# A change to a kernel

A Trainium2 kernel in Tile for eight cores. Each change is traced through the code before it is run; then its result is given, and at the end why.

## The inputs

From the reference program:

~~~python
D_MODEL = 1024
BATCH = 1
SEQ = 256
DEPTH = 2
CHUNK = 64
N_PREV_CHUNKS = 8
BAND = (N_PREV_CHUNKS + 1) * CHUNK
BAND_PAD = N_PREV_CHUNKS * CHUNK
D_CONV = D_MODEL // 2
D_ATT = D_MODEL - D_CONV
D_MIX = D_CONV + D_ATT
HEAD_DIM = 64
N_HEADS = D_ATT // HEAD_DIM
CONV_WIDTH = 31
MAX_REL = 128
N_REL = 2 * MAX_REL + 1
D_IN_COLS = 2 * D_CONV + 3 * D_ATT
D_FF_DENSE = 2816
N_EXPERTS = 8
TOP_K = 2
D_FF_EXPERT = 3584
N_DENSE = (DEPTH + 1) // 2
N_MOE = DEPTH // 2
EPS = 1e-6
NEG_INF = -1e30
kernel_name = "hybrid_conformer_chunkattn_moe_adaln"
_drawn_inputs = setup_float32
def setup_float32(seed: int = 0) -> dict:
    key = jax.random.key(0)
    ks = jax.random.split(key, 24)
    f32 = jnp.float32
    def nrm(k, shape, scale):
        return jax.random.normal(k, shape, f32) * scale
    return {
        "x": nrm(ks[0], (BATCH, SEQ, D_MODEL), 1.0),
        "c": nrm(ks[1], (BATCH, D_MODEL), 1.0),
        "w_ada": nrm(ks[2], (DEPTH, D_MODEL, 6 * D_MODEL), 0.5 * D_MODEL ** -0.5),
        "b_ada": nrm(ks[3], (DEPTH, 6 * D_MODEL), 0.02),
        "norm_mix_g": 1.0 + nrm(ks[4], (DEPTH, D_MODEL), 0.02),
        "norm_ffn_g": 1.0 + nrm(ks[5], (DEPTH, D_MODEL), 0.02),
        "w_in": nrm(ks[6], (DEPTH, D_MODEL, D_IN_COLS), D_MODEL ** -0.5),
        "w_out": nrm(ks[7], (DEPTH, D_MIX, D_MODEL), D_MIX ** -0.5),
        "conv_w": nrm(ks[8], (DEPTH, CONV_WIDTH, 1, D_CONV), CONV_WIDTH ** -0.5),
        "conv_b": nrm(ks[9], (DEPTH, D_CONV), 0.02),
        "conv_ln_g": 1.0 + nrm(ks[10], (DEPTH, D_CONV), 0.02),
        "conv_ln_b": nrm(ks[11], (DEPTH, D_CONV), 0.02),
        "q_norm_g": 1.0 + nrm(ks[12], (DEPTH, HEAD_DIM), 0.02),
        "k_norm_g": 1.0 + nrm(ks[13], (DEPTH, HEAD_DIM), 0.02),
        "rel_bias": nrm(ks[14], (DEPTH, N_HEADS, N_REL), 0.5),
        "ffn_w_gate": nrm(ks[15], (N_DENSE, D_MODEL, D_FF_DENSE), D_MODEL ** -0.5),
        "ffn_w_up": nrm(ks[16], (N_DENSE, D_MODEL, D_FF_DENSE), D_MODEL ** -0.5),
        "ffn_w_down": nrm(ks[17], (N_DENSE, D_FF_DENSE, D_MODEL), D_FF_DENSE ** -0.5),
        "moe_w_router": nrm(ks[18], (N_MOE, D_MODEL, N_EXPERTS), D_MODEL ** -0.5),
        "moe_b_router": nrm(ks[19], (N_MOE, N_EXPERTS), 0.01),
        "moe_w_gate": nrm(ks[20], (N_MOE, N_EXPERTS, D_MODEL, D_FF_EXPERT), D_MODEL ** -0.5),
        "moe_w_up": nrm(ks[21], (N_MOE, N_EXPERTS, D_MODEL, D_FF_EXPERT), D_MODEL ** -0.5),
        "moe_w_down": nrm(ks[22], (N_MOE, N_EXPERTS, D_FF_EXPERT, D_MODEL), D_FF_EXPERT ** -0.5),
    }
def setup_float32(seed=0):
    import zlib
    import numpy as np
    out = dict(_drawn_inputs(seed))
    spreads = {}
    factors = {'norm_mix_g': 8.0,
     'norm_ffn_g': 2.881,
     'conv_b': 4.939,
     'conv_ln_g': 5.16,
     'conv_ln_b': 8.0,
     'q_norm_g': 8.0,
     'k_norm_g': 8.0,
     'moe_b_router': 3.891}
    for name, (base, spread) in spreads.items():
        noise = np.random.default_rng([zlib.crc32(name.encode()), seed]).standard_normal(out[name].shape)
        drawn = base * np.exp(spread * noise) if base else spread * noise
        out[name] = __import__('jax').numpy.asarray(drawn.astype(out[name].dtype))
    for name, factor in factors.items():
        out[name] = (out[name] * factor).astype(out[name].dtype)
    return out
def setup_inputs():
    return {k: jnp.asarray(v).astype(jnp.bfloat16) for k, v in setup_float32(0).items()}
~~~

## The kernel

This version passes the check below. Parts that the changes do not touch are left out, as marked.

~~~python
from concourse import mybir
import concourse.bass as bass
BF = mybir.dt.bfloat16
FH = mybir.dt.float16
F32 = mybir.dt.float32
ACTF = mybir.ActivationFunctionType
ALU = mybir.AluOpType
AX = mybir.AxisListType
CORES = ("core_a", "core_b", "hbm")
G = [list(range(8))]
EPS = 1e-6
C = 112
FB = 512
NB = 7
NA = 3
def input_shard_spec():
    return {
        "c": (None, CORES),
        "w_ada": (None, CORES, None),
        "conv_w": (None, None, None, CORES),
        "conv_b": (None, CORES),
        "conv_ln_g": (None, CORES),
        "conv_ln_b": (None, CORES),
        "rel_bias": (None, CORES, None),
        "ffn_w_gate": (None, None, CORES),
        "ffn_w_up": (None, None, CORES),
        "ffn_w_down": (None, CORES, None),
        "moe_w_gate": (None, CORES, None, None),
        "moe_w_up": (None, CORES, None, None),
        "moe_w_down": (None, CORES, None, None),
    }
def kernel(tc, ins, outs):
    nc = tc.nc
    V, A, T, P, SP = nc.vector, nc.scalar, nc.tensor, nc.gpsimd, nc.sync
    from contextlib import ExitStack
    with ExitStack() as es:
        pool = es.enter_context(tc.sbuf_pool(name="main", bufs=1))
        moe = es.enter_context(tc.sbuf_pool(name="moe", bufs=1))
        pp = es.enter_context(tc.psum_pool(name="ps", bufs=1))
        dpool = es.enter_context(tc.tile_pool(name="dr", bufs=1, space=bass.MemoryType.DRAM))
        early_cm = tc.sbuf_pool(name="early", bufs=1)
        early = early_cm.__enter__()
        def mk(p, shape, dt, name, **kw):
            return p.tile(shape, dt, name=name, **kw)
        def mm(n=512):
            return pp.tile([128, n], F32, name="mm", tag="mm", bufs=4)
        def sm(shape, dt=F32):
            return pp.tile(shape, dt, name="sm", tag="sm", bufs=2)
        es.enter_context(tc.manual_schedule(engines={mybir.EngineType.PE, mybir.EngineType.DVE, mybir.EngineType.Activation}))
        c_t = mk(pool, [128, 1], BF, "c_t")
        A.dma_start(out=c_t[:], in_=ins["c"].rearrange("o p -> p o"))
        A.preload_act_table_set("natural_log_exp_and_others")
        adat = [mk(moe, sh, BF, f"ada{i}", tag=tg, bufs=NA) for i, (sh, tg) in enumerate((([128, 8, FB], "moe_w_gate"), ([128, 8, FB], "moe_w_up"), ([128, 4, 1024], "wd")))]
        adaf = [t[:].rearrange("p a b -> p (a b)") for t in adat]
        def ada(l, j):
            i = l * 6 + j
            return adaf[i // 4][:, (i % 4) * 1024:(i % 4) * 1024 + 1024]
        wq = []
        def wdma(out, in_, depth=3):
            d = SP.dma_start(out=out, in_=in_)
            if len(wq) >= depth:
                tc.add_manual_dep(d.ins, wq[-depth], mybir.DependencyInfo(mybir.DependencyClass.Sync, mybir.DependencyReason.DATA), reason="pace")
            wq.append(d.ins.name)
            return d
        SP.dma_start(out=adaf[0][:, 0:2048], in_=ins["w_ada"][0, :, 0:2048])
        x_sb = mk(early, [128, 2, 1024], BF, "x_sb", tag="xs4", bufs=1)
# ... lines 67 to 70 left out
        A.dma_start(out=gn[:, 0], in_=ins["norm_mix_g"].rearrange("l (p k) -> p l k", k=8))
        A.dma_start(out=b_ada[:, 0], in_=ins["b_ada"][0].rearrange("(j p k) -> p j k", j=6, k=8))
        ident = mk(pool, [128, 128], BF, "ident")
        V.memset(ident[:], 1.0)
        P.affine_select(out=ident[:], in_=ident[:], pattern=[[-1, 128]], compare_op=ALU.is_equal, fill=0.0, base=0, channel_multiplier=1)
# ... lines 76 to 84 left out
        V.tensor_copy(idf[:], ident[:])
        idh = mk(pool, [128, 128], FH, "idh")
        V.tensor_copy(idh[:], ident[:])
        id2 = mk(pool, [128, 64], BF, "id2")
        V.tensor_tensor(out=id2[:], in0=ident[:, 0:64], in1=ident[:, 64:128], op=ALU.add)
# ... lines 90 to 98 left out
        for t, v in ((flip, 1.0), (ustr, 1.0), (onesd, 1.0 / 1024), (ones1, 1.0), (ones8, 1.0 / 512)):
            V.memset(t[:], v)
        zz = [mk(pool, [128, 288], FH, f"zz{l}") for l in range(2)]
        for l in range(2):
            V.memset(zz[l][:], 0.0)
# ... lines 104 to 107 left out
        def load_win(l):
            v = ins["w_in"][l].rearrange("(p k) (j c) -> p k j c", k=8, j=5)
            for k in range(8):
                wdma(win[l][:, k], v[:, k, :, bass.ds(pid * 64, 64)], 4)
        def load_wo(l):
            v = ins["w_out"][l].rearrange("(h c) d -> h c d", h=2)
            for h in range(2):
                SP.dma_start(out=wo[l][h * 64:h * 64 + 64, :], in_=v[h, bass.ds(pid * 64, 64), :])
        ext = mk(dpool, [2, 384], BF, "ext")
        bias = [mk(pool, [128, 2, 256], BF, f"bias{l}") for l in range(2)]
        def read_bias(l):
            for m in range(2):
                n = 128 * (m + 1)
                o = l * 384 + 128 - 128 * m
                base = ext[:, :]
                ap = bass.AP(tensor=base.tensor, offset=base.offset + o, ap=[[1, 128], [1, n]])
                SP.dma_start(out=bias[l][:, m, 0:n], in_=ap)
        load_win(0)
        cbv = mk(pool, [64, 3, 2], BF, "cbv")
        qkg = mk(pool, [64, 2, 2], BF, "qkg")
        for i, nm in enumerate(("conv_b", "conv_ln_g", "conv_ln_b")):
            SP.dma_start(out=cbv[:, i], in_=ins[nm].rearrange("l p -> p l"))
        SP.dma_start(out=qkg[:, 0], in_=ins["q_norm_g"].rearrange("l p -> p l"))
# ... lines 131 to 144 left out
        FT = [(0, 128), (128, 128), (256, 96)]
        for i, (o, n) in enumerate(FT):
            wdma(fd[0:n, i, :], ins["ffn_w_down"][0, o:o + n, :])
        load_win(1)
# ... lines 149 to 151 left out
        SP.dma_start(out=wr[:], in_=ins["moe_w_router"][0].rearrange("(p k) e -> p k e", k=8))
        SP.dma_start(out=br[:], in_=ins["moe_b_router"][0:1, :].broadcast_to([32, 8]))
        def load_moe(p, b, wg, wu, wd, nbuf, depth=3):
            for lst, nm in ((wg, "moe_w_gate"), (wu, "moe_w_up")):
                t = mk(p, [128, 8, FB], BF, f"{nm}{b}", tag=nm, bufs=nbuf)
                v = ins[nm][0, 0].rearrange("(p k) f -> p k f", k=8)
                for k in range(0, 8, 2):
                    wi = wdma(t[:, k:k + 2, :], v[:, k:k + 2, b * FB:b * FB + FB], depth)
                    if b == NA and k == 0 and nm == "moe_w_gate":
                        tc.add_manual_dep(wi.ins, cmi.ins.name, mybir.DependencyInfo(mybir.DependencyClass.Sync, mybir.DependencyReason.DATA), reason="after")
# ... lines 162 to 170 left out
        def rsqrt(out, in_, scale=1.0):
            n = out.shape[0]
            A.activation(out=out, in_=in_, func=ACTF.Ln, scale=scale, bias=epst[0:n, :])
            A.activation(out=out, in_=out, func=ACTF.Exp, scale=-0.5)
        def sig(tmp, g, scale=1.0, bias=None):
            n = tmp.shape[0]
            A.activation(out=tmp, in_=g, func=ACTF.Relu, bias=c80[0:n, :] if bias is None else bias, scale=scale)
            A.activation(out=tmp, in_=tmp, func=ACTF.Exp, scale=-1.0, bias=c80[0:n, :])
            A.activation(out=tmp, in_=tmp, func=ACTF.Ln, bias=1.0)
            A.activation(out=tmp, in_=tmp, func=ACTF.Exp, scale=-1.0)
        def gate(out, g, mul, tmp):
            sig(tmp, g)
            V.tensor_tensor(out=out, in0=mul, in1=tmp, op=ALU.mult)
        def spin(n):
            junk = pp.tile([128, 512], F32, name="junk", tag="acc1", bufs=1)[:].rearrange("p (a b) -> p a b", a=4)
            for i in range(n):
                T.matmul(junk, lhsT=ident[:], rhs=ident[:].unsqueeze(1).broadcast_to([128, 4, 128]), start=(i == 0), stop=(i == n - 1))
        cth = mk(pool, [128, 1], F32, "cth")
        cf = mk(pool, [128, 1], F32, "cf")
# ... lines 190 to 192 left out
        V.tensor_tensor(out=cact[:, 1:2], in0=cf[:], in1=cact[:, 0:1], op=ALU.subtract)
        modv = mk(pool, [128, 2, 6, 8], F32, "modv")
        def ada_mm(cols):
            ps = sm([128, len(cols) * 8, 2])
            for i, (l, j) in enumerate(cols):
                w = ada(l, j).rearrange("p (q k) -> p k q", k=8)
                for k in range(8):
                    T.matmul(ps[:, i * 8 + k, :], lhsT=w[:, k, :], rhs=cact[:], start=True, stop=True)
            return ps
        def ada_send(ps, n, tag):
            src = mk(pool, [128, n * 8], F32, f"msrc{tag}")
            V.tensor_reduce(out=src[:], in_=ps[:], axis=AX.X, op=ALU.add)
            dst = mk(pool, [128, 8, n * 8], F32, f"mdst{tag}")
            with tc.collective(replica_groups=G, shared_outs=[dst[:]], sems=1, stream=f"m{tag}") as cc:
                inc = cc.remote_dma_broadcast_einops(dst[:], src[:], remote_sem=cc.sems[0], repeat="R p f -> S p R f")
                cc.wait_inc(cc.sems[0], inc, acquire=[dst[:]])
            return dst
        def mod_sum(dst, l, j0, nj, off):
            s = modv[:, l, j0:j0 + nj, :].rearrange("p j k -> p (j k)")
            V.tensor_reduce(out=s, in_=dst[:, :, off:off + nj * 8].rearrange("p r f -> p f r"), axis=AX.X, op=ALU.add)
            V.tensor_tensor(out=s, in0=s, in1=b_ada[:, l, j0:j0 + nj, :].rearrange("p j k -> p (j k)"), op=ALU.add)
        Ag = mk(pool, [128, 2, 2, 8], F32, "Ag")
        def mk_A(w, l):
            V.scalar_tensor_tensor(out=Ag[:, w, l, :], in0=modv[:, l, 1 + 3 * w, :], scalar=1.0, in1=gn[:, w, l, :], op0=ALU.add, op1=ALU.mult)
# ... lines 217 to 222 left out
        def prep_w2(l):
            return P.tensor_tensor(out=W2[:, l * 16:l * 16 + 16], in0=id2[:].unsqueeze(1).broadcast_to([128, 16, 64]), in1=w2c[:, l * 16:l * 16 + 16].unsqueeze(2).broadcast_to([128, 16, 64]), op=ALU.mult)
        def mask_bias(l):
            V.memset(bias[l][64:128, 0, 64:128], -1e30)
            V.memset(bias[l][64:128, 1, 192:256], -1e30)
        P.affine_select(out=flip[:], in_=flip[:], pattern=[[1, 128]], compare_op=ALU.is_equal, fill=0.0, base=-127, channel_multiplier=1)
        rst = mk(early, [128, 2], F32, "rst")
        sqj = mk(early, [128, 1024], BF, "sqj", tag="sqj", bufs=1)
        for m in range(2):
            A.activation(out=sqj[:], in_=x_sb[:, m, :], func=ACTF.Square, accum_out=rst[:, m:m + 1])
        rsqrt(rst[:], rst[:], 1.0 / 1024)
        xT = mk(early, [128, 8, 256], BF, "xT")
        def xtr(m):
            ps = pp.tile([128, 8, 128], BF, name="mm", tag="mm", bufs=4)
            for k in range(8):
                T.transpose(ps[:, k, :], x_sb[:, m, :].rearrange("p (q k) -> p k q", k=8)[:, k, :], ident[:])
            V.tensor_copy(xT[:, :, m * 128:m * 128 + 128], ps[:])
        xtr(0)
        xtr(1)
        ps = ada_mm([(0, 0), (0, 1)])
# ... lines 243 to 247 left out
        ps = sm([128, 32], BF)
# ... lines 249 to 251 left out
        A.activation(out=rx[:], in_=prx[:], func=ACTF.Copy)
        xn = mk(early, [128, 8, 256], F32, "xn")
        V.tensor_tensor(out=xn[:, 0:6], in0=xT[:, 0:6], in1=prx[:].unsqueeze(1).broadcast_to([128, 6, 256]), op=ALU.mult)
# ... lines 255 to 260 left out
        tc.add_manual_dep(w20.ins, xnp.ins.name, mybir.DependencyInfo(mybir.DependencyClass.NoSync, mybir.DependencyReason.DATA), reason="order")
# ... lines 262 to 276 left out
        def early_small():
            V.tensor_copy(cbf[:], cbv[:])
            V.tensor_scalar(out=c80b[:], in0=cbf[:, 2, :], scalar1=80.0, scalar2=None, op0=ALU.add)
            V.scalar_tensor_tensor(out=gqk[:], in0=qkg[:, 0], scalar=0.125, in1=qkg[:, 1], op0=ALU.mult, op1=ALU.mult)
            own_x()
            P.dma_start(out=gn[:, 1], in_=ins["norm_ffn_g"].rearrange("l (p k) -> p l k", k=8))
            P.dma_start(out=b_ada[:, 1], in_=ins["b_ada"][1].rearrange("(j p k) -> p j k", j=6, k=8))
            w21 = prep_w2(1)
            tc.add_manual_dep(w21.ins, hlp.ins.name, mybir.DependencyInfo(mybir.DependencyClass.NoSync, mybir.DependencyReason.DATA), reason="order")
            P.iota(iot[:], pattern=[[1, C]], base=0, channel_multiplier=0, allow_small_or_imprecise_dtypes=True)
            P.affine_select(out=ustr[:], in_=ustr[:], pattern=[[1, 128]], compare_op=ALU.is_gt, fill=0.0, base=0, channel_multiplier=-1)
        xown = mk(pool, [128, 8, 32], F32, "xown")
        def own_x():
            ps = sm([128, 8, 32], BF)
            for k in range(8):
                T.transpose(ps[:, k, :], xo_sb[:].rearrange("p (q k) -> p k q", k=8)[:, k, :], ident[0:32, 0:32])
            V.tensor_copy(xown[:], ps[:])
        def send_half(src, name, hh):
            dst = mk(pool, [128, 8, 128], FH, f"rcv_{name}{hh}", tag=f"rcv{hh}", bufs=1)
            with tc.collective(replica_groups=G, shared_outs=[dst[:]], sems=1, stream=f"a2a{name}{hh}") as cc:
                inc = cc.remote_dma_broadcast_einops(dst[:], src[:].rearrange("p s k t -> p s (k t)"), remote_sem=cc.sems[0], rearrange="R p S f -> S p R f")
                cc.wait_inc(cc.sems[0], inc, acquire=[dst[:]])
            return dst
        def sum_half(dst):
            ps = mm()
            for r in range(8):
                T.matmul(ps[:, 0:128], lhsT=idh[:], rhs=dst[:, r, :], start=(r == 0), stop=(r == 7))
            return ps
        def snd_tiles(name):
            return [mk(pool, [128, 8, 4, 32], FH, f"snd_{name}{hh}", tag=f"snd{hh}", bufs=1) for hh in range(2)]
        def snd_copy(snd, ps, k, gvec):
            o = snd[k // 4][:, :, k % 4, :]
            src = ps.rearrange("p (s t) -> p s t", s=8)
            if k % 2 == 1:
                V.tensor_scalar(out=o, in0=src, scalar1=gvec[:, k:k + 1], scalar2=None, op0=ALU.mult)
            else:
                A.activation(out=o, in_=src, func=ACTF.Copy, scale=gvec[:, k:k + 1])
        def send_partials(lhs, rhs_list, name, gvec, after=None):
            snd = snd_tiles(name)
            nl = len(rhs_list) - 1
            pss = [mm() for _ in range(4)]
            if nl:
                for k in range(8):
                    for i in range(nl):
                        T.matmul(pss[k // 2][:, k % 2 * 256:k % 2 * 256 + 256], lhsT=lhs(i, k), rhs=rhs_list[i], start=(i == 0 and k % 2 == 0), stop=False, skip_group_check=True)
            dsts = []
            for kk in range(0, 8, 2):
                for k in (kk, kk + 1):
                    ps = pss[k // 2][:, k % 2 * 256:k % 2 * 256 + 256]
                    if nl:
                        T.matmul(ps, lhsT=lhs(nl, k), rhs=rhs_list[nl], start=False, stop=True, skip_group_check=True)
                    else:
                        T.matmul(ps, lhsT=lhs(0, k), rhs=rhs_list[0], start=(k == kk), stop=True, skip_group_check=True)
                for k in (kk, kk + 1):
                    snd_copy(snd, pss[k // 2][:, k % 2 * 256:k % 2 * 256 + 256], k, gvec)
                if kk % 4 == 2:
                    dsts.append(send_half(snd[kk // 4], name, kk // 4))
            if after is not None:
                after()
            return [sum_half(d) for d in dsts]
        def resid(pss):
            for hh, ps in enumerate(pss):
                V.tensor_tensor(out=xown[:, hh * 4:hh * 4 + 4], in0=xown[:, hh * 4:hh * 4 + 4], in1=ps[:, 0:128].rearrange("p (k t) -> p k t", k=4), op=ALU.add)
        def own_h(w, l, hb=None):
            sq = mk(pool, [128, 8, 32], BF, "osq", tag="osq", bufs=2)
            for hh in range(2):
                A.activation(out=sq[:, hh * 4:hh * 4 + 4], in_=xown[:, hh * 4:hh * 4 + 4], func=ACTF.Square)
            spin(2)
            ps = sm([128, 32])
            for k in range(8):
                T.matmul(ps[:], lhsT=onesd[:], rhs=sq[:, k, :], start=(k == 0), stop=(k == 7))
            t1 = mk(pool, [128, 8, 32], F32, "ot1", tag="ot1", bufs=2)
            V.tensor_tensor(out=t1[:], in0=xown[:], in1=Ag[:, w, l, :].unsqueeze(2).broadcast_to([128, 8, 32]), op=ALU.mult)
            r = mk(pool, [128, 32], F32, "or", tag="or", bufs=2)
            rsqrt(r[:], ps[:])
            V.tensor_tensor(out=t1[:], in0=t1[:], in1=r[:].unsqueeze(1).broadcast_to([128, 8, 32]), op=ALU.mult)
            if hb is not None:
                V.tensor_tensor(out=hb, in0=t1[:], in1=modv[:, l, 3 * w, :].unsqueeze(2).broadcast_to([128, 8, 32]), op=ALU.add)
                return
            h = mk(pool, [128, 8, 32], F32, "oh", tag="oh", bufs=1)
            V.tensor_tensor(out=h[:], in0=t1[:], in1=modv[:, l, 3 * w, :].unsqueeze(2).broadcast_to([128, 8, 32]), op=ALU.add)
            return h
        def ag_h(w, l):
            hb = mk(pool, [128, 32, 8], FH, "hb", tag="hb", bufs=2)
            own_h(w, l, hb[:].rearrange("p t k -> p k t"))
            spin(13)
            dst = mk(early, [128, 256, 8], FH, f"hall{w}{l}", tag="hall", bufs=1)
            with tc.collective(replica_groups=G, shared_outs=[dst[:]], sems=1, stream=f"ag{w}{l}") as cc:
                inc = cc.remote_dma_broadcast_einops(dst[:].rearrange("p (r t) k -> p r (t k)", r=8), hb[:].rearrange("p t k -> p (t k)"), remote_sem=cc.sems[0], repeat="R p f -> S p R f")
                cc.wait_inc(cc.sems[0], inc, acquire=[dst[:]])
            return dst
        def mix(l, hr, hl, lo=None):
            ag = mm()
            for k in range(8):
                T.matmul(ag[:, 0:256], lhsT=win[l][:, k, 0:2, :].rearrange("p j c -> p (j c)"), rhs=hr(k), start=(k == 0), stop=(k == 7))
            qkv = [mm(), mm()]
            for m in range(2):
                for k in range(8):
                    T.matmul(qkv[m][:, 0:192], lhsT=hl(k, m), rhs=win[l][:, k, 2:5, :].rearrange("p j c -> p (j c)"), start=(k == 0), stop=(k == 7 and lo is None))
            tg = mk(early, [64, 256], F32, "tg", tag="tg", bufs=1)
            sig(tg[:], ag[64:128, 0:256])
# ... lines 378 to 381 left out
            qn = mk(early, [128, 2, 2, 64], F32, "qn", tag="qn", bufs=1)
            vs = mk(early, [128, 2, 64], FH, "vs", tag="vs", bufs=1)
            def qknorm():
                for m in range(2):
                    A.activation(out=sq[:, m].rearrange("p a b -> p (a b)"), in_=qkv[m][:, 0:128], func=ACTF.Square)
                V.tensor_reduce(out=ss[:], in_=sq[:].rearrange("p m a b -> p (m a) b"), axis=AX.X, op=ALU.add)
                rsqrt(ss[:], ss[:], 1.0 / 64)
                for m in range(2):
                    V.tensor_tensor(out=qn[:, m], in0=qkv[m][:, 0:128].rearrange("p (a b) -> p a b", a=2), in1=ss[:, 2 * m:2 * m + 2].unsqueeze(2).broadcast_to([128, 2, 64]), op=ALU.mult)
            if lo is None:
                qknorm()
            else:
                early_small()
            def lopass(m):
                for k in range(8):
                    T.matmul(qkv[m][:, 0:192], lhsT=lo(k, m), rhs=win[l][:, k, 2:5, :].rearrange("p j c -> p (j c)"), start=False, stop=(k == 7))
            pc = sm([64, 256])
            for j in range(16):
                T.matmul(pc[:], lhsT=W2[:, l * 16 + j, :], rhs=zz[l][:, 2 * j:2 * j + 256], start=(j == 0), stop=(j == 15))
            zc = mk(early, [64, 256], F32, "zc", tag="zc", bufs=1)
            zs = mk(early, [64, 2, 256], BF, "zs", tag="zs", bufs=1)
            V.tensor_scalar(out=zs[:, 0], in0=pc[:], scalar1=cbf[:, 0, l:l + 1], scalar2=None, op0=ALU.add)
            A.activation(out=zs[:, 1], in_=pc[:], func=ACTF.Square, bias=cbf[:, 0, l:l + 1])
            A.activation(out=zc[:], in_=pc[:], func=ACTF.Identity, bias=cbf[:, 0, l:l + 1])
            if lo is None:
                spin(2)
            else:
                lopass(0)
            pst = sm([1, 512])
            T.matmul(pst[:], lhsT=ones1[:], rhs=zs[:].rearrange("p a b -> p (a b)"), start=True, stop=True)
            if lo is not None:
                lopass(1)
            st = mk(early, [1, 512], F32, "st", tag="st", bufs=1)
            V.tensor_copy(st[:, 0:256], pst[:, 0:256])
            A.activation(out=st[:, 256:512], in_=pst[:, 256:512], func=ACTF.Copy)
            sta = mk(early, [8, 512], F32, "sta", tag="sta", bufs=1)
            with tc.collective(replica_groups=G, shared_outs=[sta[:]], sems=1, stream=f"st{l}") as cc:
                inc = cc.remote_dma_broadcast_einops(sta[:], st[:], remote_sem=cc.sems[0], repeat="R p f -> S (R p) f")
                cc.wait_inc(cc.sems[0], inc, acquire=[sta[:]])
            if lo is not None:
                pa = ada_mm([(0, j) for j in range(2, 6)])
                qknorm()
                d1 = ada_send(pa, 4, "b")
            for m in range(2):
                A.activation(out=vs[:, m], in_=qkv[m][:, 128:192], func=ACTF.Copy)
            pt = sm([128, 256])
            for m in range(2):
                T.transpose(pt[:, m * 128:m * 128 + 128], qn[:, m].rearrange("p a b -> p (a b)"), idf[:])
            qT = mk(early, [64, 256], F32, "qT", tag="qT", bufs=1)
            kT = mk(early, [64, 256], F32, "kT", tag="kT", bufs=1)
            V.tensor_scalar(out=qT[:], in0=pt[0:64, :], scalar1=gqk[:, l:l + 1], scalar2=None, op0=ALU.mult)
            A.activation(out=kT[:], in_=pt[64:128, :], func=ACTF.Copy)
            if l == 0:
                mask_bias(0)
            me = mk(early, [64, 256], F32, "me", tag="qsq", bufs=1)
            va = mk(early, [64, 256], F32, "va", tag="va", bufs=1)
            def ln_head():
                psum = mm()
                T.matmul(psum[0:64, :], lhsT=ones8[:], rhs=sta[:], start=True, stop=True)
                A.activation(out=me[:], in_=psum[0:64, 0:256], func=ACTF.Square)
                V.tensor_tensor(out=zc[:], in0=zc[:], in1=psum[0:64, 0:256], op=ALU.subtract)
                V.tensor_tensor(out=va[:], in0=psum[0:64, 256:512], in1=me[:], op=ALU.subtract)
                V.tensor_scalar(out=va[:], in0=va[:], scalar1=0.0, scalar2=None, op0=ALU.max)
                rsqrt(va[:], va[:])
            if lo is not None:
                ln_head()
            Pm = []
            for m in range(2):
                n = 128 * (m + 1)
                ps = mm()
                T.matmul(ps[:, 0:n], lhsT=flip[:], rhs=bias[l][:, m, 0:n], start=True, stop=False)
                T.matmul(ps[:, 0:n], lhsT=qT[:, m * 128:m * 128 + 128], rhs=kT[:, 0:n], start=False, stop=True)
                mx = mk(early, [128, 1], F32, "mx", tag="mx", bufs=2)
                V.tensor_reduce(out=mx[:], in_=ps[:, 0:n], axis=AX.X, op=ALU.max, negate=True)
                pe = mk(early, [128, 256], F32, "pe", tag="pe", bufs=2)
                sme = mk(early, [128, 1], F32, "sme", tag="sme", bufs=2)
                A.activation(out=pe[:, 0:n], in_=ps[:, 0:n], func=ACTF.Exp, bias=mx[:], accum_out=sme[:])
                Pm.append((pe, sme, n))
                if m == 0 and lo is None:
                    ln_head()
            yT = mk(early, [128, 256], FH, "yT", tag="yT", bufs=1)
            th = mk(early, [64, 256], F32, "th", tag="tg", bufs=1)
            def ln_mid():
                V.tensor_tensor(out=zc[:], in0=zc[:], in1=va[:], op=ALU.mult)
                sig(th[:], zc[:], cbf[:, 1, l:l + 1], c80b[:, l:l + 1])
                V.tensor_scalar(out=va[:], in0=zc[:], scalar1=cbf[:, 1, l:l + 1], scalar2=cbf[:, 2, l:l + 1], op0=ALU.mult, op1=ALU.add)
            ln_mid()
            Pb = []
            for pe, sme, n in Pm:
                ri = mk(early, [128, 1], F32, "ri", tag="ri", bufs=2)
                V.reciprocal(ri[:], sme[:])
                pb = mk(early, [128, 256], FH, "pb", tag="pb", bufs=2)
                V.tensor_scalar(out=pb[:, 0:n], in0=pe[:, 0:n], scalar1=ri[:], scalar2=None, op0=ALU.mult)
                Pb.append(pb)
            ppt = sm([128, 3, 128], FH)
            T.transpose(ppt[:, 0], Pb[0][:, 0:128], idh[:])
            T.transpose(ppt[:, 1], Pb[1][:, 0:128], idh[:])
            T.transpose(ppt[:, 2], Pb[1][:, 128:256], idh[:])
            pT = mk(early, [128, 3, 128], FH, "pT", tag="pT", bufs=1)
            V.tensor_copy(pT[:], ppt[:])
            po = sm([64, 256])
            T.matmul(po[:, 0:128], lhsT=vs[:, 0], rhs=pT[:, 0], start=True, stop=True)
            T.matmul(po[:, 128:256], lhsT=vs[:, 0], rhs=pT[:, 1], start=True, stop=False)
            T.matmul(po[:, 128:256], lhsT=vs[:, 1], rhs=pT[:, 2], start=False, stop=True)
            V.tensor_copy(yT[64:128, :], po[:])
            if l == 0:
                mod_sum(d1, 0, 2, 4, 0)
                mk_A(1, 0)
                spin(2)
            else:
                spin(6)
            V.tensor_tensor(out=yT[0:64, :], in0=va[:], in1=th[:], op=ALU.mult)
            wv = wo[l][:].rearrange("c (q k) -> c k q", k=8)
            def mods():
                if l == 0:
                    pa = ada_mm([(1, j) for j in range(6)])
                    mask_bias(1)
                    dc.append(ada_send(pa, 6, "c"))
                else:
                    spin(6)
            ps = send_partials(lambda i, k: wv[:, k, :], [yT[:]], f"mix{l}", modv[:, l, 2, :], mods)
            resid(ps)
        dc = []
        mix(0, lambda k: hT0[:, k, :], lambda k, m: hT0[:, k, m * 128:m * 128 + 128], lambda k, m: hL0[:, k, m * 128:m * 128 + 128])
        hall = ag_h(1, 0)
        pgs = [[mm() for _ in FT], [mm()] + [pp.tile([128, 512], F32, name=f"up{i}", tag=f"acc{i}", bufs=1) for i in range(2)]]
        ths = [mk(early, [128, 256], F32, f"fth{i}") for i in range(3)]
        hid = []
        for w, t in ((0, fg), (1, fu)):
            for i, (o, n) in enumerate(FT):
                for k in range(8):
                    T.matmul(pgs[w][i][0:n, 0:256], lhsT=t[:, k, o:o + n], rhs=hall[:, :, k], start=(k == 0), stop=(k == 7))
        for i, (o, n) in enumerate(FT):
            sig(ths[i][0:n, :], pgs[0][i][0:n, 0:256])
            V.tensor_tensor(out=ths[i][0:n, :], in0=pgs[0][i][0:n, 0:256], in1=ths[i][0:n, :], op=ALU.mult)
            hd = mk(early, [128, 256], FH, f"hid{i}")
            V.tensor_tensor(out=hd[0:n, :], in0=ths[i][0:n, :], in1=pgs[1][i][0:n, 0:256], op=ALU.mult)
            hid.append(hd[0:n, :])
        mod_sum(dc[0], 1, 0, 6, 0)
        mk_A(0, 1)
        mk_A(1, 1)
        fdv = fd[:].rearrange("p i (q k) -> p i k q", k=8)
        ps = send_partials(lambda i, k: fdv[0:FT[i][1], i, k, :], hid, "ffn0", modv[:, 0, 5, :], lambda: spin(14))
        resid(ps)
        hall1 = ag_h(0, 1)
        mix(1, lambda k: hall1[:, :, k], lambda k, m: hall1[:, m * 128:m * 128 + 128, k])
        wrf = mk(pool, [128, 8, 8], F32, "wrf")
        V.tensor_copy(wrf[:], wr[:])
        brf = mk(pool, [1, 8], F32, "brf")
        V.tensor_copy(brf[:], br[0:1, :])
        onef = mk(pool, [1, 32], F32, "onef")
        V.memset(onef[:], 1.0)
        h2 = own_h(1, 1)
        pl = sm([32, 8])
        hb2 = mk(pool, [128, 8, 32], FH, "hb2")
        A.activation(out=hb2[:], in_=h2[:], func=ACTF.Copy)
        T.matmul(pl[:], lhsT=onef[:], rhs=brf[:], start=True, stop=False)
        for k in range(8):
            T.matmul(pl[:], lhsT=h2[:, k, :], rhs=wrf[:, k, :], start=False, stop=(k == 7))
        ph = pp.tile([32, 1024], FH, name="mm", tag="mm", bufs=4)
        for k in range(8):
            T.transpose(ph[:, k * 128:k * 128 + 128], hb2[:, k, :], idh[:])
        lg = pl
        mx8 = mk(pool, [32, 8], F32, "mx8")
        V.max(out=mx8[:], in_=lg[:])
        nv1 = mk(pool, [32, 1], F32, "nv1")
        V.tensor_scalar(out=nv1[:], in0=mx8[:, 0:1], scalar1=-1.0, scalar2=None, op0=ALU.mult)
        ee = mk(pool, [32, 8], F32, "ee")
        A.activation(out=ee[:], in_=lg[:], func=ACTF.Exp, bias=nv1[:])
        hsnd = mk(pool, [32, 1024], FH, "hsnd")
        A.activation(out=hsnd[:, 0:512], in_=ph[:, 0:512], func=ACTF.Copy)
        V.tensor_copy(hsnd[:, 512:1024], ph[:, 512:1024])
        V.scalar_tensor_tensor(out=ee[:], in0=lg[:], scalar=mx8[:, 1:2], in1=ee[:], op0=ALU.is_ge, op1=ALU.mult)
        es_ = mk(pool, [32, 1], F32, "es_")
        V.tensor_reduce(out=es_[:], in_=ee[:], axis=AX.X, op=ALU.add)
        V.reciprocal(es_[:], es_[:])
        cmbf = mk(pool, [32, 8], F32, "cmbf")
        cmi = V.tensor_scalar(out=cmbf[:], in0=ee[:], scalar1=es_[:], scalar2=None, op0=ALU.mult)
        htok = mk(pool, [128, 2, 1024], FH, "htok")
        ctok = mk(pool, [128, 2, 8], F32, "ctok")
        for dst, src, nm in ((htok, hsnd, "h"), (ctok, cmbf, "c")):
            with tc.collective(replica_groups=G, shared_outs=[dst[:]], sems=1, stream=f"moeag{nm}") as cc:
                inc = cc.remote_dma_broadcast_einops(
                    dst[:], src[:], remote_sem=cc.sems[0], repeat="R (a b) c -> S (R a) b c", sizes={"a": 16, "b": 2})
                cc.wait_inc(cc.sems[0], inc, acquire=[dst[:]])
        spin(18)
        early_cm.__exit__(None, None, None)
        late = es.enter_context(tc.sbuf_pool(name="late", bufs=1, reuse_waits="tile"))
        wg, wu, wd = list(moe_w[0]), list(moe_w[1]), list(moe_w[2])
        for b in range(NA, NA + 3):
            load_moe(late, b, wg, wu, wd, 3, 4)
        for b in range(NA + 3, NB):
            load_moe(moe, b, wg, wu, wd, NA, 4)
        pidv = V.partition_id()
        cm = mk(pool, [128, 2], F32, "cm")
        sel = mk(pool, [128, 2], BF, "sel")
        V.tensor_scalar(out=sel[:], in0=ctok[:, :, bass.ds(pidv, 1)].rearrange("p f o -> p (f o)"), scalar1=0.0, scalar2=None, op0=ALU.is_gt)
        V.tensor_copy(cm[:], ctok[:, :, bass.ds(pidv, 1)].rearrange("p f o -> p (f o)"))
        pp_ = sm([128, 2])
        T.matmul(pp_[:, 0:1], lhsT=ustr[:], rhs=sel[:, 0:1], start=True, stop=False, skip_group_check=True)
        T.matmul(pp_[:, 0:1], lhsT=ustr[:], rhs=sel[:, 1:2], start=False, stop=False, skip_group_check=True)
        T.matmul(pp_[:, 1:2], lhsT=ustr[:], rhs=sel[:, 0:1], start=False, stop=False, skip_group_check=True)
        T.matmul(pp_[:, 1:2], lhsT=ustr[:], rhs=sel[:, 1:2], start=False, stop=False, skip_group_check=True)
        T.matmul(pp_[:, 1:2], lhsT=ident[:], rhs=sel[:, 0:1], start=False, stop=True, skip_group_check=True)
        pos = mk(pool, [128, 2], F32, "pos")
        V.tensor_copy(pos[:], pp_[:])
        self32 = mk(pool, [128, 2], F32, "self32")
        V.tensor_copy(self32[:], sel[:])
        onec = mk(pool, [128, 1], BF, "onec")
        P.memset(onec[:], 1.0)
        pcn = sm([1, 1])
        for f in range(2):
            T.matmul(pcn[:], lhsT=sel[:, f:f + 1], rhs=onec[:], start=(f == 0), stop=(f == 1))
        cnti = mk(pool, [1, 1], mybir.dt.int32, "cnti")
        snd = snd_tiles("moe")
        cnt = []
        def moe_pass(p):
            psh = pos
            if p:
                psh = mk(pool, [128, 2], F32, f"pos{p}")
                V.tensor_scalar(out=psh[:], in0=pos[:], scalar1=-float(p * C), scalar2=None, op0=ALU.add)
            PM = mk(pool, [128, 2, C], FH, f"PM{p}", tag="PM", bufs=1)
            PC = mk(pool, [128, 2, C], BF, f"PC{p}", tag="PC", bufs=1)
            for f in range(2):
                V.tensor_scalar(out=PM[:, f], in0=iot[:], scalar1=psh[:, f:f + 1], scalar2=self32[:, f:f + 1], op0=ALU.is_equal, op1=ALU.mult)
            hg = mk(pool, [128, 8, C], FH, f"hg{p}", tag="hg", bufs=1)
            for hh in range(2):
                ps = mm()
                for q in range(4):
                    k = hh * 4 + q
                    for f in range(2):
                        T.matmul(ps[:, q * C:q * C + C], lhsT=htok[:, f, k * 128:k * 128 + 128], rhs=PM[:, f], start=(f == 0), stop=(f == 1))
                o = hg[:, hh * 4:hh * 4 + 4, :].rearrange("p k c -> p (k c)")
                if hh == 0:
                    V.tensor_copy(o, ps[:, 0:4 * C])
                else:
                    A.activation(out=o, in_=ps[:, 0:4 * C], func=ACTF.Copy)
            for f in range(2):
                V.tensor_scalar(out=PC[:, f], in0=iot[:], scalar1=psh[:, f:f + 1], scalar2=cm[:, f:f + 1], op0=ALU.is_equal, op1=ALU.mult)
            if p == 0:
                V.tensor_copy(cnti[:], pcn[:])
            pcp = sm([C, 2, 128], BF)
            for f in range(2):
                T.transpose(pcp[:, f], PC[:, f], ident[:])
            PCT = mk(pool, [C, 128, 2], BF, f"PCT{p}", tag="PCT", bufs=1)
            V.tensor_copy(PCT[:].rearrange("c p f -> c f p"), pcp[:])
            acc = [pp.tile([128, 4, C], F32, name=f"acc{p}{i}", tag=f"acc{i}", bufs=1) for i in range(2)]
            hids = {}
            if p == 0:
                pwg, pwu, pwd = wg, wu, wd
            else:
                pwg, pwu, pwd = [], [], []
            def reload(b):
                for lst, nm in ((pwg, "moe_w_gate"), (pwu, "moe_w_up")):
                    t = mk(late, [128, 8, FB], BF, f"{nm}{b}r{p}", tag=nm, bufs=3)
                    v = ins[nm][0, 0].rearrange("(p k) f -> p k f", k=8)
                    SP.dma_start(out=t[:], in_=v[:, :, b * FB:b * FB + FB])
                    lst.append(t)
                t = mk(late, [128, 4, 1024], BF, f"wd{b}r{p}", tag="wd", bufs=3)
                SP.dma_start(out=t[:], in_=ins["moe_w_down"][0, 0, b * FB:b * FB + FB, :].rearrange("(i p) d -> p i d", p=128))
                pwd.append(t)
            def gu(b):
                pg, pu = mm(), mm()
                for w, ps in ((pwg[b], pg), (pwu[b], pu)):
                    for i in range(4):
                        for k in range(8):
                            T.matmul(ps[:, i * C:i * C + C], lhsT=w[:, k, i * 128:i * 128 + 128], rhs=hg[:, k, :], start=(k == 0), stop=(k == 7))
                tmp = mk(pool, [128, 4 * C], F32, "mtmp", tag="mtmp", bufs=2)
                sig(tmp[:], pg[:, 0:4 * C])
                hd = mk(pool, [128, 4, C], BF, "mhid", tag="mhid", bufs=2)
                V.tensor_tensor(out=tmp[:], in0=pg[:, 0:4 * C], in1=tmp[:], op=ALU.mult)
                V.tensor_tensor(out=hd[:].rearrange("p i c -> p (i c)"), in0=tmp[:], in1=pu[:, 0:4 * C], op=ALU.mult)
                hids[b] = hd
            def down(b):
                for i in range(4):
                    wv = pwd[b][:, i, :].rearrange("p (q k) -> p k q", k=8)
                    for k in range(8):
                        T.matmul(acc[k // 4][:, k % 4, :], lhsT=wv[:, k, :], rhs=hids[b][:, i, :], start=(b == 0 and i == 0 and k % 4 == 0), stop=False, skip_group_check=True)
            for b in range(NB):
                if p:
                    reload(b)
                gu(b)
                if b:
                    down(b - 1)
                if b == 3 and p == 0:
                    cnt.append(nc.values_load(cnti[0:1, 0:1], min_val=0, max_val=256, skip_runtime_bounds_check_because="a count of 256 zero-one flags"))
            yt = mk(pool, [128, 8, C], BF, f"yt{p}", tag="yt", bufs=1)
            ysd = mk(pool, [C, 8, 128], BF, f"ysd{p}", tag="ysd", bufs=1)
            wvl = [pwd[NB - 1][:, i, :].rearrange("p (q k) -> p k q", k=8) for i in range(4)]
            def last_down(hh):
                for k in range(hh * 4, hh * 4 + 4):
                    for i in range(4):
                        T.matmul(acc[hh][:, k % 4, :], lhsT=wvl[i][:, k, :], rhs=hids[NB - 1][:, i, :], start=False, stop=(i == 3), skip_group_check=True)
            def tail_yt(hh):
                for k in range(hh * 4, hh * 4 + 4):
                    eng = V.tensor_copy if k % 2 else A.copy
                    eng(yt[:, k], acc[hh][:, k % 4])
            def tail_tr(hh):
                py = sm([C, 4, 128], BF)
                for k in range(4):
                    T.transpose(py[:, k], yt[:, hh * 4 + k, :], ident[:])
                A.copy(ysd[:, hh * 4:hh * 4 + 2], py[:, 0:2])
                V.tensor_copy(ysd[:, hh * 4 + 2:hh * 4 + 4], py[:, 2:4])
            def tail_sc(hh):
                for kk in range(hh * 4, hh * 4 + 4, 2):
                    ps = mm()
                    for k in (kk, kk + 1):
                        T.matmul(ps[:, k % 2 * 256:k % 2 * 256 + 256], lhsT=ysd[:, k, :], rhs=PCT[:].rearrange("c p f -> c (p f)"), start=(k == kk), stop=True, skip_group_check=True)
                    for k in (kk, kk + 1):
                        src = ps[:, k % 2 * 256:k % 2 * 256 + 256]
                        if p == 0:
                            snd_copy(snd, src, k, modv[:, 1, 5, :])
                        else:
                            o = snd[k // 4][:, :, k % 4, :]
                            V.scalar_tensor_tensor(out=o, in0=src.rearrange("p (s t) -> p s t", s=8), scalar=modv[:, 1, 5, k:k + 1], in1=o, op0=ALU.mult, op1=ALU.add)
            last_down(0)
            last_down(1)
            tail_yt(0)
            tail_tr(0)
            tail_yt(1)
            tail_sc(0)
            tail_tr(1)
            tail_sc(1)
        moe_pass(0)
        with tc.If(cnt[0] > C):
            moe_pass(1)
            with tc.If(cnt[0] > 2 * C):
                moe_pass(2)
        dsts = [send_half(snd[hh], "moe", hh) for hh in range(2)]
        resid([sum_half(d) for d in dsts])
        xb = mk(pool, [128, 8, 32], BF, "xb")
        V.tensor_copy(xb[:], xown[:])
        po = sm([32, 8, 128], BF)
        for k in range(8):
            T.transpose(po[:, k], xb[:, k, :], ident[:])
        fin = mk(pool, [32, 128, 8], BF, "fin")
        fv = fin[:].rearrange("t p k -> t k p")
        V.tensor_copy(fv[:, 0:4], po[:, 0:4])
        A.copy(fv[:, 4:8], po[:, 4:8])
        fall = mk(pool, [128, 2, 1024], BF, "fall")
        with tc.collective(replica_groups=G, shared_outs=[fall[:]], sems=1, stream="fin") as cc:
            inc = cc.remote_dma_broadcast_einops(
# ... lines 724 to 727 left out
~~~

## The check

Each version is built for the chip and then run in the instruction-level simulator with its race detector on. The run must end, and the outputs must be finite and agree with the reference within bounds. A version can fail by a data race, a semaphore race, a deadlock, NaN or inf, wrong values, a read of memory that it has not written, or a refusal by the build. The simulator fills memory that was never written with NaN and refuses most reads of bytes that still belong to an earlier tile. Tile gives a tile its slot at its first write; tiles of one tag take their slots in the order in which the code first writes them, while other ready work may be reordered; a deadlock over slots is found when the kernel is built.

## Change 1, to the kernel above

~~~diff
--- before.py
+++ after.py
@@ -9,7 +9,7 @@
 CORES = ("core_a", "core_b", "hbm")
 G = [list(range(8))]
 EPS = 1e-6
-C = 112
+C = 128
 FB = 512
 NB = 7
 NA = 3
@@ -531,6 +531,8 @@
         V.tensor_copy(brf[:], br[0:1, :])
         onef = mk(pool, [1, 32], F32, "onef")
         V.memset(onef[:], 1.0)
+        t0s = mk(pool, [128, 1], F32, "t0s")
+        P.memset(t0s[:], 0.0)
         h2 = own_h(1, 1)
         pl = sm([32, 8])
         hb2 = mk(pool, [128, 8, 32], FH, "hb2")
@@ -564,6 +566,12 @@
                 inc = cc.remote_dma_broadcast_einops(
                     dst[:], src[:], remote_sem=cc.sems[0], repeat="R (a b) c -> S (R a) b c", sizes={"a": 16, "b": 2})
                 cc.wait_inc(cc.sems[0], inc, acquire=[dst[:]])
+        gub = [mm() for _ in range(4)]
+        for i, t in enumerate(gub):
+            if i % 2:
+                A.activation(out=t[:], in_=t0s[:].broadcast_to([128, 512]), func=ACTF.Copy)
+            else:
+                V.memset(t[:], 0.0)
         spin(18)
         early_cm.__exit__(None, None, None)
         late = es.enter_context(tc.sbuf_pool(name="late", bufs=1, reuse_waits="tile"))
@@ -592,9 +600,19 @@
         pcn = sm([1, 1])
         for f in range(2):
             T.matmul(pcn[:], lhsT=sel[:, f:f + 1], rhs=onec[:], start=(f == 0), stop=(f == 1))
-        cnti = mk(pool, [1, 1], mybir.dt.int32, "cnti")
+        cnti = mk(pool, [1, 2], mybir.dt.int32, "cnti")
+        V.tensor_copy(cnti[:, 0:1], pcn[:])
+        V.tensor_scalar(out=cnti[:, 1:2], in0=pcn[:], scalar1=16.0, scalar2=float(C), op0=ALU.max, op1=ALU.min)
         snd = snd_tiles("moe")
         cnt = []
+        shr = {}
+        def width():
+            r = nc.values_load(cnti[0:1, 1:2], engines=[mybir.EngineType.PE, mybir.EngineType.DVE, mybir.EngineType.Activation], min_val=16, max_val=C, skip_runtime_bounds_check_because="clamped before the load")
+            for eng in (T, A, V):
+                shr[eng] = eng.shape_register(0)
+                eng.move_shape([shr[eng]], [[(1, r)] if eng is T else [(C, 4), (1, r)]])
+        def dyn(p, eng, ap):
+            return ap if p else ap.shape_from_register(shr[eng])
         def moe_pass(p):
             psh = pos
             if p:
@@ -604,9 +622,9 @@
             PC = mk(pool, [128, 2, C], BF, f"PC{p}", tag="PC", bufs=1)
             for f in range(2):
                 V.tensor_scalar(out=PM[:, f], in0=iot[:], scalar1=psh[:, f:f + 1], scalar2=self32[:, f:f + 1], op0=ALU.is_equal, op1=ALU.mult)
-            hg = mk(pool, [128, 8, C], FH, f"hg{p}", tag="hg", bufs=1)
+            hg = mk(pool, [128, 8, C], BF, f"hg{p}", tag="hg", bufs=1)
             for hh in range(2):
-                ps = mm()
+                ps = sm([128, 512])
                 for q in range(4):
                     k = hh * 4 + q
                     for f in range(2):
@@ -618,8 +636,6 @@
                     A.activation(out=o, in_=ps[:, 0:4 * C], func=ACTF.Copy)
             for f in range(2):
                 V.tensor_scalar(out=PC[:, f], in0=iot[:], scalar1=psh[:, f:f + 1], scalar2=cm[:, f:f + 1], op0=ALU.is_equal, op1=ALU.mult)
-            if p == 0:
-                V.tensor_copy(cnti[:], pcn[:])
             pcp = sm([C, 2, 128], BF)
             for f in range(2):
                 T.transpose(pcp[:, f], PC[:, f], ident[:])
@@ -627,6 +643,8 @@
             V.tensor_copy(PCT[:].rearrange("c p f -> c f p"), pcp[:])
             acc = [pp.tile([128, 4, C], F32, name=f"acc{p}{i}", tag=f"acc{i}", bufs=1) for i in range(2)]
             hids = {}
+            if p == 0:
+                width()
             if p == 0:
                 pwg, pwu, pwd = wg, wu, wd
             else:
@@ -641,11 +659,11 @@
                 SP.dma_start(out=t[:], in_=ins["moe_w_down"][0, 0, b * FB:b * FB + FB, :].rearrange("(i p) d -> p i d", p=128))
                 pwd.append(t)
             def gu(b):
-                pg, pu = mm(), mm()
+                pg, pu = (mm(), mm()) if p else gub[b % 2 * 2:b % 2 * 2 + 2]
                 for w, ps in ((pwg[b], pg), (pwu[b], pu)):
                     for i in range(4):
                         for k in range(8):
-                            T.matmul(ps[:, i * C:i * C + C], lhsT=w[:, k, i * 128:i * 128 + 128], rhs=hg[:, k, :], start=(k == 0), stop=(k == 7))
+                            T.matmul(dyn(p, T, ps[:, i * C:i * C + C]), lhsT=w[:, k, i * 128:i * 128 + 128], rhs=dyn(p, T, hg[:, k, :]), start=(k == 0), stop=(k == 7))
                 tmp = mk(pool, [128, 4 * C], F32, "mtmp", tag="mtmp", bufs=2)
                 sig(tmp[:], pg[:, 0:4 * C])
                 hd = mk(pool, [128, 4, C], BF, "mhid", tag="mhid", bufs=2)
@@ -656,7 +674,7 @@
                 for i in range(4):
                     wv = pwd[b][:, i, :].rearrange("p (q k) -> p k q", k=8)
                     for k in range(8):
-                        T.matmul(acc[k // 4][:, k % 4, :], lhsT=wv[:, k, :], rhs=hids[b][:, i, :], start=(b == 0 and i == 0 and k % 4 == 0), stop=False, skip_group_check=True)
+                        T.matmul(dyn(p, T, acc[k // 4][:, k % 4, :]), lhsT=wv[:, k, :], rhs=dyn(p, T, hids[b][:, i, :]), start=(b == 0 and i == 0 and k % 4 == 0), stop=False, skip_group_check=True)
             for b in range(NB):
                 if p:
                     reload(b)
@@ -666,16 +684,18 @@
                 if b == 3 and p == 0:
                     cnt.append(nc.values_load(cnti[0:1, 0:1], min_val=0, max_val=256, skip_runtime_bounds_check_because="a count of 256 zero-one flags"))
             yt = mk(pool, [128, 8, C], BF, f"yt{p}", tag="yt", bufs=1)
+            P.memset(yt[:], 0.0)
             ysd = mk(pool, [C, 8, 128], BF, f"ysd{p}", tag="ysd", bufs=1)
             wvl = [pwd[NB - 1][:, i, :].rearrange("p (q k) -> p k q", k=8) for i in range(4)]
             def last_down(hh):
                 for k in range(hh * 4, hh * 4 + 4):
                     for i in range(4):
-                        T.matmul(acc[hh][:, k % 4, :], lhsT=wvl[i][:, k, :], rhs=hids[NB - 1][:, i, :], start=False, stop=(i == 3), skip_group_check=True)
+                        T.matmul(dyn(p, T, acc[hh][:, k % 4, :]), lhsT=wvl[i][:, k, :], rhs=dyn(p, T, hids[NB - 1][:, i, :]), start=False, stop=(i == 3), skip_group_check=True)
             def tail_yt(hh):
-                for k in range(hh * 4, hh * 4 + 4):
-                    eng = V.tensor_copy if k % 2 else A.copy
-                    eng(yt[:, k], acc[hh][:, k % 4])
+                if hh == 0:
+                    V.tensor_copy(dyn(p, V, yt[:, 0:4]), dyn(p, V, acc[0][:]))
+                else:
+                    A.activation(out=dyn(p, A, yt[:, 4:8]), in_=dyn(p, A, acc[1][:]), func=ACTF.Copy)
             def tail_tr(hh):
                 py = sm([C, 4, 128], BF)
                 for k in range(4):
~~~

### Trace

1. The diff in order.
 - `C` goes from 112 to 128. Shapes using it: `iot`, `PM`, `PC`, `hg`, `pcp`, `PCT`, `mtmp`, `mhid`, `yt`, `ysd`, `py`, `acc`, and the `If` thresholds.
 - `t0s` [128,1] F32 is added and zeroed on gpsimd.
 - `gub` takes four `mm` tiles, zeroed alternately by V and A, before `spin(18)`.
 - `cnti` becomes [1,2], written before the pass. `width()` loads column 1 on three engines and sets shape registers. `dyn` applies them when p is 0.
 - `hg` becomes BF, and its PSUM tiles move from `mm` to `sm`.
 - The old `cnti` copy inside the pass is removed.
 - `gu`, `down` and `last_down` matmuls run r columns wide in pass 0, and `gu` uses `gub`.
 - `yt` is zeroed on gpsimd. `tail_yt` becomes one instruction per half, r wide.

2. PSUM with C = 128. `acc` is `[128, 4, C]` F32: 4·128·4 = 2048 bytes, exactly one bank. `ps[:, q * C:q * C + C]` at q = 3 spans 384..511, inside 512. Tags: `mm` 4 + `sm` 2 + `acc0` + `acc1` = 8 banks. `sm([128, 512])` is 2 KiB, the size `sm([1, 512])` already has. Partition counts: `pcp`, `PCT`, `ysd` and `py` start with C = 128, the maximum. The Trainium skill's PSUM page caps one matmul output at a bank of 512 fp32, which holds.

3. SBUF growth per partition: `PM` 64, `PC` 64, `hg` 256, `mtmp` 512, `mhid` 256, `yt` 256, `iot` at most 64, plus `t0s` and `cnti` at a few bytes. `PCT` and `ysd` keep their free sizes. This is about 1.5 KB; the total cannot be formed because tiles are left out.

4. Who holds the `mm` slots? The last `mm` tile before `gub` is `ph`, read by the two `hsnd` copies. Those precede the `gub` writes on A and V, and the earlier `mm` tiles were consumed by `resid`, `mix` and similar. The `gub` tiles then own all four slots. Could a later `mm()` wait on them inside pass 0 before they end? Between them, `pp_`, `pcn`, both hg tiles and `pcp` use `sm`. `gu` in pass 0 takes `gub` instead of `mm()`. The next `mm()` is in `tail_sc(0)`, after `gu(6)`, which is the last user of `gub[0:2]`; `gub[2:4]` ends at `gu(5)`. No cycle there. This explains why hg had to move off `mm`: with `mm()` left in place PE would have waited on a `gub` slot.

5. `sm` with two slots: `pp_` slot 0, `pcn` slot 1, hg0 slot 0, hg1 slot 1, `pcp` slot 0. hg0 needs `V.tensor_copy(pos[:], pp_[:])`, issued earlier on V. hg1 needs both readers of `pcn`; both `cnti` writes now stand before the pass. Had the old copy remained after the hg evacuation, `pcn` would have kept its slot while A and V waited on hg1. The removal and the move agree. `pcp` needs hg0 read by V, which precedes it. In the tail, `py` is read by A and V before the second `py` is needed. Closed.

6. The count. `V.tensor_copy(cnti[:, 0:1], pcn[:])` and the `tensor_scalar` with max 16 and min 128 write both columns as int32. Integers up to 256 are exact in fp32. V reads PSUM with one tensor input, which is legal. `width()` reads column 1 later on PE, DVE and Activation; PE waits on V, whose writes depend only on earlier PE matmuls. `cnt` at b = 3 reads column 0, written under the same name.

7. Does the r-wide shape match each access pattern? For T, `(1, r)`: `ps[:, i*C:i*C+C]`, `hg[:, k, :]`, `acc[k // 4][:, k % 4, :]` and `hids[b][:, i, :]` are each one dimension of step 1. For V and A, `[(C, 4), (1, r)]`: `yt[:, 0:4]` and `acc[0][:]` both have row step C = 128 elements, four rows, then unit step. Both match, in and out. r lies between 16 and 128, so no run crosses its row. The registers are set in `width()`, before `gu(0)`, on each engine's own program order. No printed line sets another shape register.

8. Columns r..127 in `gu`. `sig(tmp[:], pg[:, 0:4 * C])` reads all 512 columns. Do those past r hold data? `gub` is zeroed over [128,512] first. A matmul with `start` clears the bank's bits, and per the Trainium skill's PSUM page only bits are cleared and unwritten bytes keep their data. So the tail stays 0 through all reuses: b = 0, 2, 4, 6 on tiles 0 and 1, b = 1, 3, 5 on tiles 2 and 3. sig(0): relu(80), exp(0) = 1, ln 2, exp gives 0.5; then 0·0.5·0 = 0. Finite.

9. Reuse of `gub` without a new tile. `gu(2)` on PE overwrites `gub[0:2]` that A and V read for `gu(0)`. These are dependencies on one tile, which Tile tracks as write-after-read; the operands are slices of the same tile and overlap. PE is in order, and A and V need nothing from `gu(2)` to finish `gu(0)`. Does the four-group layout in a bank lose sums? Each i runs k = 0..7 to its end before the next i issues `start`, so cleared bits touch only finished groups.

10. `acc` in pass 0. b = 0, i = 0, k = 0 sets `start`, clearing the bank; k = 1..3 find clear bits and overwrite r columns, and later trips add. `acc[1]` does the same at k = 4. All 28 block steps use the same r, `last_down` included. Columns past r of `acc` are never written: who reads them? Only `tail_yt`, which is limited to r. Closed.

11. `yt`. `P.memset(yt[:], 0.0)` fills all 8·128 elements in SBUF, legal for gpsimd. V and A then overwrite [0:r]; Tile orders the overlap across engines. `tail_tr` transposes 128 columns, zeros past r. `PCT` rows past the count are zero, since `PC` is nonzero only where `iot` equals a used position. Zero times zero, no NaN. In passes 1 and 2 the memset precedes the full-width copy and the previous `yt` has been consumed.

12. Zeroing operands. `t0s[:].broadcast_to([128, 512])` is an SBUF source written by `P.memset` before; the A output is F32 in PSUM, a legal 4-byte write. V memset into F32 PSUM is likewise legal.

13. Values. With count ≤ 128, pass 0 covers every token. With more, r = 128 and pass 1 covers positions 128..255 via `pos - 128`. `tc.If(cnt[0] > 2 * C)` becomes > 256, never true against `max_val=256`; whether the builder objects to a never-taken branch is not shown, and the body is still well formed. `hg` in BF rounds h to 8 bits of mantissa before products with BF weights; `hd` is already BF. The router still uses fp32 `h2`, so expert choice is unchanged.

14. Weighing. No printed line gives a certain fault. What remains open is how the builder treats register shapes in dependency tracking, SBUF space, and bf16 rounding of `hg`. The riskiest new access is the full-width read of `pg` past r columns, closed by `V.memset(t[:], 0.0)` and its A counterpart over all of `gub`. The forecast is a pass.

Verdict before the run: it passes the check (chance of passing: 77 in 100).

### Result

The version passed the check.

## Why change 1 passed

A near version deadlocked:

~~~text
concourse.bass_interp.DeadlockException: Deadlock detected!
Tile mm_2195 (needed by I-2196, InstMatmult from kernel.py::709) is waiting for a slot of tag 'mm' (without tag= or offset=, a tile's tag is its name) of pool 'ps' (bufs=4); all of that tag's slots are held by mm_1275, mm_1276, mm_1277, mm_1278.
If the tiles on a line above must be live at the same time, raise bufs= for their tag or give some of them another tag.
Core 0, ins I-2197, InstMatmult from kernel.py::709 deadlocked waiting for instruction I-2196, InstMatmult from kernel.py::709 to start in instruction I-2197
[cut]
~~~

From that version to this one:

~~~diff
--- before.py
+++ after.py
@@ -660,5 +660,5 @@
                 pwd.append(t)
             def gu(b):
-                pg, pu = gub[b % 2 * 2], gub[b % 2 * 2 + 1]
+                pg, pu = (mm(), mm()) if p else gub[b % 2 * 2:b % 2 * 2 + 2]
                 for w, ps in ((pwg[b], pg), (pwu[b], pu)):
                     for i in range(4):
~~~

The easiest place to break was the lifetime of the four `gub` tiles. They fill every slot of tag `mm` (`bufs=4`), and a slot returns only after its tile's last access. The next `mm()` taken in program order is in `tail_sc(0)` of pass 0.

In this version the line `pg, pu = (mm(), mm()) if p else gub[b % 2 * 2:b % 2 * 2 + 2]` ends `gub` inside pass 0. `gu(5)` is the last use of `gub[2:4]` and `gu(6)` of `gub[0:2]`, both ahead of that request.

The near version used `gub` in every pass, so `gu` in `moe_pass(1)` and `moe_pass(2)` still had to access those tiles. Its message says all slots are held by `mm_1275` to `mm_1278`, four tiles numbered in a row, as `gub` makes them. Counted through the printed lines and the diff, `kernel.py::709` is the `T.matmul` in `tail_sc`, so the waiter `mm_2195` is its `ps = mm()`. The message gives no pass, but pass 0's request is the first after `gub`. That matmul precedes the pass 1 accesses in PE order, so neither side could go first. Tile finds this while building, so no program results.

The slot rule comes from the message and the check's statement on slots. The values past r hold because `gub` is zeroed in full and, by the PSUM page, `start` clears bits, not data.

On a chip. No chip run of this version is shown, and a pass in the simulator leaves that open.

The trace in hindsight. The forecast was right. Step 4 decided it: after `gub`, no `mm()` comes before `tail_sc(0)`, and the last users are `gu(6)` and `gu(5)`. It never says that the `if p` arm keeps passes 1 and 2 off `gub`, and step 14 ranks the columns past r above slot lifetime.

Step 5 is false in "while A and V waited on hg1". Only `A.activation` reads the second `ps`; V reads the first, builds `PC` and would reach the old `cnti` copy, freeing `pcn`. That copy alone would have made no cycle (not run).

Step 8 rests on the left-out setting of `c80`. The result settles, for the simulator, step 14's doubts on register shapes, SBUF space and bf16 `hg`.

To carry over. When a change preallocates every slot of a tag and reuses those tiles in a routine called several times, find each tile's last access over all calls and compare it with the next request for that tag.
